# A change to a kernel

A Trainium2 kernel in Tile for eight cores. Each change is traced through the code before it is run; then its result is given, and at the end why.

## The inputs

From the reference program:

~~~python
D_MODEL = 1024
BATCH = 1
SEQ = 512
DEPTH = 2
GRID_W = 64
CTX_LEN = 256
N_BRANCH = 4
BRANCH_W = D_MODEL // 2
CONV_W = 3
MLSTM_HEADS = 4
MLSTM_HD = BRANCH_W // MLSTM_HEADS
MLSTM_CHUNK = 64
POOL_WINDOWS = (2, 4, 8, 16)
POOL_GW = BRANCH_W // len(POOL_WINDOWS)
ATT_HEAD_DIM = 64
ATT_Q_HEADS = BRANCH_W // ATT_HEAD_DIM
ATT_KV_HEADS = 2
ATT_WINDOW = 128
ATT_BLOCK = 128
ROPE_BASE = 10000.0
SC_W = BRANCH_W
D_FF = 2816
EPS = 1e-6
SPLITS = (BRANCH_W, BRANCH_W, BRANCH_W, BRANCH_W, 4 * MLSTM_HEADS,
          BRANCH_W,
          ATT_Q_HEADS * ATT_HEAD_DIM, ATT_KV_HEADS * ATT_HEAD_DIM, ATT_KV_HEADS * ATT_HEAD_DIM,
          SC_W, SC_W, SC_W,
          N_BRANCH * D_MODEL)
IN_WIDTH = sum(SPLITS)
kernel_name = 'hybrid_mlstm_pool_swa_conv_diffusion_block'
_drawn_inputs = setup_float32
def setup_float32(seed: int = 0) -> dict:
    key = jax.random.key(0)
    ks = jax.random.split(key, 20)
    D = D_MODEL
    nrm = lambda k, shape, s: jax.random.normal(k, shape, jnp.float32) * s
    x = nrm(ks[0], (BATCH, SEQ, D), 1.0)
    c = nrm(ks[1], (BATCH, D), 1.0)
    ctx = nrm(ks[2], (BATCH, CTX_LEN, D), 1.0)
    c_ctx = nrm(ks[3], (D,), 1.0)
    w_mod = nrm(ks[4], (DEPTH, D, 6 * D), 0.5 * D ** -0.5)
    b_mod = nrm(ks[5], (DEPTH, 6 * D), 0.01)
    norm_g = 1.0 + nrm(ks[6], (DEPTH, 4, D), 0.05)
    w_in = nrm(ks[7], (DEPTH, D, IN_WIDTH), D ** -0.5)
    mlstm_qk_conv = nrm(ks[8], (DEPTH, CONV_W, 2 * BRANCH_W), CONV_W ** -0.5)
    in_bias = nrm(ks[9], (DEPTH, 2, MLSTM_HEADS), 0.1)
    f_bias = jnp.linspace(3.0, 6.0, MLSTM_HEADS)[None, None] + nrm(ks[10], (DEPTH, 2, MLSTM_HEADS), 0.1)
    mlstm_gate_bias = jnp.concatenate([in_bias, f_bias], axis=1)
    pool_w = nrm(ks[11], (DEPTH, len(POOL_WINDOWS), POOL_GW, POOL_GW), POOL_GW ** -0.5)
    pool_scale = 1.0 + nrm(ks[12], (DEPTH, BRANCH_W), 0.05)
    attn_sink = nrm(ks[13], (DEPTH, ATT_Q_HEADS), 0.5)
    sconv_w = nrm(ks[14], (DEPTH, CONV_W, SC_W), CONV_W ** -0.5)
    w_branch = nrm(ks[15], (DEPTH, N_BRANCH, BRANCH_W, D), BRANCH_W ** -0.5)
    w_out = nrm(ks[16], (DEPTH, D, D), D ** -0.5)
    ffn_up = nrm(ks[17], (DEPTH, D, 2 * D_FF), D ** -0.5)
    ffn_conv = nrm(ks[18], (DEPTH, CONV_W, 2 * D_FF), CONV_W ** -0.5)
    ffn_down = nrm(ks[19], (DEPTH, D_FF, D), D_FF ** -0.5)
    return {'x': x, 'c': c, 'ctx': ctx, 'c_ctx': c_ctx, 'w_mod': w_mod, 'b_mod': b_mod, 'norm_g': norm_g,
            'w_in': w_in, 'mlstm_qk_conv': mlstm_qk_conv, 'mlstm_gate_bias': mlstm_gate_bias,
            'pool_w': pool_w, 'pool_scale': pool_scale, 'attn_sink': attn_sink, 'sconv_w': sconv_w,
            'w_branch': w_branch, 'w_out': w_out, 'ffn_up': ffn_up, 'ffn_conv': ffn_conv, 'ffn_down': ffn_down}
def setup_float32(seed=0):
    import zlib
    import numpy as np
    out = dict(_drawn_inputs(seed))
    spreads = {}
    factors = {}
    for name, (base, spread) in spreads.items():
        noise = np.random.default_rng([zlib.crc32(name.encode()), seed]).standard_normal(out[name].shape)
        drawn = base * np.exp(spread * noise) if base else spread * noise
        out[name] = jnp.asarray(drawn.astype(out[name].dtype))
    for name, factor in factors.items():
        out[name] = (out[name] * factor).astype(out[name].dtype)
    return out
def setup_inputs():
    return {k: jnp.asarray(v).astype(jnp.bfloat16) for k, v in setup_float32(0).items()}
~~~

## The kernel

This version passes the check below. Parts that the changes do not touch are left out, as marked.

~~~python
import numpy as np
import ml_dtypes
from concourse import bass, mybir
BF = mybir.dt.bfloat16
F32 = mybir.dt.float32
AF = mybir.ActivationFunctionType
OP = mybir.AluOpType
AX = mybir.AxisListType
GROUPS = [list(range(8))]
NEG = -1.0e30
EPS = 1e-6
SHARD8 = ("core_a", "core_b", "hbm")
def input_shard_spec():
    return {
        "x": (None, SHARD8, None),
        "ctx": (None, SHARD8, None),
    }
def _tables():
    bf = ml_dtypes.bfloat16
    i = np.arange(128)
    ident = np.eye(128, dtype=np.float32)
    perm = np.zeros((128, 128), np.float32)
# ... lines 23 to 40 left out
    for g, w in enumerate((2, 4, 8, 16)):
        hf = w // 2
        def band(sblk, tblk, nblk):
            T = nblk * 128
            s = sblk * 128 + i[:, None]
            tt = tblk * 128 + i[None, :]
            lo = np.clip(tt - hf, 0, T)
            hi = np.clip(tt + hf, 0, T)
            return np.where((s >= lo) & (s < hi), 1.0 / (hi - lo), 0.0) - (s == tt)
# ... lines 50 to 55 left out
def kernel(tc, ins, outs):
# ... lines 57 to 61 left out
    with tc.sbuf_pool(name="wp", bufs=1) as wp, \
# ... lines 63 to 68 left out
        V, S, G, PE = nc.vector, nc.scalar, nc.gpsimd, nc.tensor
        def after(load, gate):
            tc.add_manual_dep(load.ins, gate.ins.name, mybir.DependencyInfo(mybir.DependencyClass.Sync, mybir.DependencyReason.DATA), reason="pace")
            return load
        def gated(load, gate):
            return load if gate is None else after(load, gate)
        def mark():
            return len(nc.cur_bb.bb.instructions)
        def pin(start, eng):
            ins_ = [i for i in nc.cur_bb.bb.instructions[start:] if i.engine == eng]
            for a, b in zip(ins_, ins_[1:]):
                tc.add_manual_dep(b, a.name, mybir.DependencyInfo(mybir.DependencyClass.NoSync, mybir.DependencyReason.DATA), reason="order")
        def mm(out, lhsT, rhs, start, stop):
            return PE.matmul(out, lhsT=lhsT, rhs=rhs, start=start, stop=stop)
        def big():
            return pmm.tile([128, 1024], F32, tag="mm", name="mm")
        def small():
            return psm.tile([128, 512], F32, tag="sm", name="smp")
        ps = nc.sync.partition_id()
        pg = nc.gpsimd.partition_id()
        def wtile(j):
            return wp.tile([128, 1024], BF, tag="W%d" % j, name="W%d" % j)
        def mod_src(l, c0, n):
            return ins["w_mod"][l].rearrange("(k p) f -> p k f", p=128)[:, :, bass.ds(c0, n)]
        def load_mod_early(l, tiles, gate=None):
            ws = []
            for j, t_ in enumerate(tiles):
                w = wtile(t_)
                wv = w[:].rearrange("p (k f) -> p k f", k=4)
                gated(nc.sync.dma_start(out=wv, in_=mod_src(l, ps * 256, 256)[:, 4 * j:4 * j + 4, :]), gate)
                ws += [wv[:, k, :] for k in range(4)]
            return ws
        def load_mod_late(l, gate):
            src = mod_src(l, ps * 512 + 2048, 512)
            ws = []
            for k in range(8):
                w = modl[k][:, 512 * l:512 * l + 512]
                gated(nc.sync.dma_start(out=w, in_=src[:, k, :]), gate)
                ws.append(w)
            return ws
        def load_in(l, gates=None, only=None):
            gates = gates or {}
            src = ins["w_in"][l].rearrange("(k p) f -> p k f", p=128)
            W = {}
            def piece(name, width, parts, early=0):
                w = wp.tile([128, 8, width], BF, tag="w_" + name, name="w_" + name)
                for j, (o, n, c) in enumerate(parts):
                    gate = gates.get(name) if j >= early else None
                    ld = nc.sync.dma_start(out=w[:, :, o:o + n], in_=src[:, :, bass.ds(c, n)])
                    if gate is not None:
                        after(ld, gate)
                W[name] = w
            h, d = ps // 2, ps % 2
            if only is None or "tm" in only:
              piece("tm", 258, [(0, 128, h * 128 + 1024), (128, 1, d * 4 + h + 2048),
                                (129, 64, (ps // 4) * 64 + 3216), (193, 1, d * 4 + h + 2056),
                              (194, 64, ps * 64 + 2064)], 2 if l == 0 else 0)
            if only is None or "q" in only:
              piece("q", 128, [(0, 128, h * 128)])
            if only is None or "k" in only:
              piece("k", 128, [(0, 128, h * 128 + 512)])
            if only is None or "aqk" in only:
              piece("aqk", 128, [(0, 64, ps * 64 + 2576), (64, 64, (ps // 4) * 64 + 3088)])
            if only is None or "pp" in only:
              piece("pp", 128, [(0, 64, ps * 64 + 3856), (64, 64, ps * 64 + 4368)])
            if only is None or "op" in only:
              piece("op", 128, [(0, 64, ps * 64 + 1536), (64, 64, ps * 64 + 3344)])
            if only is not None and "g" not in only:
                return W
            w = wp.tile([128, 8, 512], BF, tag="w_g", name="w_g")
            for i in BR_ORDER:
                ld = nc.sync.dma_start(out=w[:, :, i * 128:i * 128 + 128], in_=src[:, :, bass.ds(ps * 128 + 4880 + i * 1024, 128)])
                if gates.get("g") is not None:
                    after(ld, gates["g"])
            W["g"] = w
            return W
        def load_mix(l, gate, free=(), order=None):
            wb = {}
            srcb = ins["w_branch"][l].rearrange("n (k p) f -> p (n k) f", p=128)
            srco = ins["w_out"][l].rearrange("(k p) f -> p k f", p=128)
            order = order or DN_ORDER
            for j in order:
                w = wtile(j)
                gated(nc.sync.dma_start(out=w[:], in_=srcb[:, j, :] if j < 16 else srco[:, j - 16, :]), None if j in free else gate)
                wb[j] = w
            return {"br": [wb[j] for j in range(16)], "o": [wb[j] for j in range(16, 24)]}
        BR_ORDER = [3, 1, 2, 0]
        DN_ORDER = [12, 13, 14, 15, 4, 5, 6, 7, 8, 9, 10, 11, 0, 1, 2, 3] + list(range(16, 24))
        def load_up(l, gate):
            wu = wp.tile([128, 8, 704], BF, tag="w_up", name="w_up")
            srcu = ins["ffn_up"][l].rearrange("(k p) f -> p k f", p=128)
            for i in range(2):
                gated(nc.sync.dma_start(out=wu[:, :, 352 * i:352 * i + 352], in_=srcu[:, :, bass.ds(ps * 352 + 2816 * i, 352)]), gate)
            return wu
        def load_dn(l, wd, pieces, gate):
            srcd = ins["ffn_down"][l].rearrange("(r f) e -> r f e", r=8)
            for (i, r) in pieces:
                P = 96 if i == 2 else 128
                w = wtile(24 + r if i == 0 else DN_ORDER[i * 8 - 8 + r])
                after(nc.sync.dma_start(out=w[0:P, :], in_=srcd[r, i * 128:i * 128 + P, :]), gate)
                wd[i, r] = w
        rowsA = cp.tile([128, 128], BF, name="rowsA")
        rowsB = cp.tile([128, 128], BF, name="rowsB")
        V.memset(rowsA[:], 0.0)
        cst = cp.tile([128, 1536], BF, name="cst")
# ... lines 174 to 180 left out
        maskE = cp.tile([128, 896], BF, name="maskE")
# ... lines 182 to 184 left out
        prow = cp.tile([1, 8], BF, name="prow")
# ... lines 186 to 192 left out
        identf = cp.tile([128, 128], F32, name="identf")
        V.tensor_copy(identf[:], ident)
        onesb = cp.tile([128, 128], BF, name="onesb")
        V.memset(onesb[:], 1.0)
        epst = cp.tile([128, 1], F32, name="epst")
        V.memset(epst[:], EPS)
        meanb = cp.tile([128, 128], BF, name="meanb")
        V.memset(meanb[:], 1.0 / 1024)
        onec = cp.tile([128, 1], F32, name="onec")
        V.memset(onec[:], 1.0)
        prmA = cp.tile([128, 128], F32, name="prmA")
        prmB = cp.tile([128, 128], F32, name="prmB")
        def flip(rows, prm):
            pt = psm.tile([128, 128], BF, tag="sm", name="ptr")
            PE.transpose(pt[:], rows[:], ident)
            V.tensor_copy(prm[:], pt[:])
        flip(rowsB, prmB)
        normg = prmB[:, 16:80].rearrange("p (l i k) -> p l i k", l=2, i=4)
        def qkc(l, t, a):
            c = 64 + l * 6 + t * 2 + a
            return prmA[:, c:c + 1]
        def fcv(l, t, g, i):
            c = 76 + 12 * i + l * 6 + t * 2 + g
            return prmA[:, c:c + 1]
        def scv(l, t):
            c = 112 + l * 3 + t
            return prmA[64:128, c:c + 1]
        def pscale(l):
            return prmA[:, 118 + l:119 + l]
        bmod = [prmB[:, 80:128], prmA[:, 0:48]]
        pbc = cp.tile([128, 8], F32, name="pbc")
        sink8 = cp.tile([128, 2], F32, name="sink8")
        maskM = cp.tile([128, 896], BF, name="maskM")
        band = cp.tile([128, 5, 128], BF, name="band")
        wpool = cp.tile([64, 2, 128], BF, name="wpool")
        tri = cp.tile([128, 896], BF, name="tri")
        cth = cp.tile([128, 16], F32, name="cth")
        S.activation(cth[:], prmB[:, 0:16], AF.Tanh, scale=0.5)
        dmy = cp.tile([128, 1], F32, name="dmy")
        def preload(func, src):
            if func == AF.Copy:
                return S.copy(dmy[:], src)
            return S.activation(dmy[:], src, func, scale=0.0, bias=epst[:])
        preload(AF.Abs_reciprocal_sqrt, cth[:, 0:1])
        cs1 = cp.tile([128, 16], F32, name="cs1")
        V.scalar_tensor_tensor(cs1[:], cth[:], 1.0, prmB[:, 0:16], OP.add, OP.mult)
        scol = cp.tile([128, 8, 2], BF, name="scol")
# ... lines 240 to 255 left out
        def late_setup(gate):
            gated(nc.sync.dma_start(out=maskM[:], in_=masks_d[bass.ds(1 - ps % 2, 1), :, :].squeeze(0)), gate)
            gated(nc.sync.dma_start(out=cst[:, 128:1536], in_=consts_d[:, 128:1536]), gate)
            gated(nc.sync.dma_start(out=band[:], in_=bands_d[bass.ds(ps // 2, 1), :, :, :].squeeze(0)), gate)
            gated(nc.sync.dma_start(out=wpool[:], in_=ins["pool_w"].rearrange("l g c d -> (g c) l d")[bass.ds(ps * 64, 64), :, :]), gate)
            flip(rowsA, prmA)
            pb = small()
            mm(pb[:, 0:8], onesb[0:1, :], prow[:], True, True)
            V.tensor_copy(pbc[:], pb[:, 0:8])
            for l in range(2):
                V.tensor_scalar(sink8[:, l:l + 1], pbc[:, 4 * l + 2:4 * l + 3], 8.0, None, OP.mult)
        def win(tab, blk, c0, w):
            o = 384 - blk * 128 + c0
            return tab[:, o:o + w]
        def bcast(out, in_, pattern, which):
            kw = {"repeat": pattern} if which == "ag" else {"rearrange": pattern}
            return out, in_, kw
        def exchange(items):
            with tc.collective(replica_groups=GROUPS, shared_outs=[o for o, _, _ in items], sems=len(items)) as cc:
                sems = cc.sems
                incs = []
                for (o, i_, kw), sem in zip(items, sems):
                    incs.append(cc.remote_dma_broadcast_einops(o, i_, remote_sem=sem, **kw))
                for (o, i_, kw), sem, inc in zip(items, sems, incs):
                    cc.wait_inc(sem, inc, acquire=[o])
        def mod_mm(parts, tag):
# ... lines 282 to 290 left out
            loc = cp.tile([128, 2 * nch], F32, tag="modloc" + tag, name="modloc")
            g_ = V.tensor_copy(loc[:], pm[:, 0:2 * nch])
            alls = cp.tile([128, 8, 2 * nch], F32, tag="modall" + tag, name="modall")
            return alls, loc, g_
        def mod_item(alls, loc):
            return bcast(alls[:], loc[:], "R p f -> S p R f", "ag")
        mods = [cp.tile([128, 6, 8, 2], F32, name="modsm%d" % l) for l in range(2)]
        def gb(l, i):
            return normg[:, l, i, :].unsqueeze(2).to_broadcast([128, 8, 2])
        def badd(l, alls, o, a, n, gate):
            md = cp.tile([128, 8, n, 2], F32, tag="mod%d" % n, name="mod")
            b_ = bmod[l][:, a:a + 8 * n].rearrange("p (r i) -> p r i", i=n).unsqueeze(3).to_broadcast([128, 8, n, 2])
            gated(V.tensor_tensor(md[:], alls[:, :, o:o + 2 * n].rearrange("p r (i w) -> p r i w", w=2), b_, OP.add), gate)
            return md[:].rearrange("p r i w -> p (r i) w")
        def mod_early(l, alls, o, gate=None):
            md = badd(l, alls, o, 0, 2, gate)
            g_ = V.scalar_tensor_tensor(mods[l][:, 0], md[:, 8:16, :], 1.0, gb(l, 0), OP.add, OP.mult)
            V.tensor_copy(mods[l][:, 1], md[:, 0:8, :])
            return g_
        def mod_late(l, alls, o, gate=None):
            md = badd(l, alls, o, 16, 4, gate)
            V.tensor_tensor(mods[l][:, 2], md[:, 0:8, :], gb(l, 1), OP.mult)
            V.scalar_tensor_tensor(mods[l][:, 3], md[:, 16:24, :], 1.0, gb(l, 2), OP.add, OP.mult)
            V.tensor_copy(mods[l][:, 4], md[:, 8:16, :])
            V.tensor_tensor(mods[l][:, 5], md[:, 24:32, :], gb(l, 3), OP.mult)
        def mcol(l, j, which, sl, w):
            return mods[l][:, j, sl, which:which + 1].to_broadcast([128, sl.stop - sl.start, w])
        xrX = cp.tile([128, 8, 64], F32, name="xrX")
        xrC = cp.tile([128, 8, 32], F32, name="xrC")
        def rstd_of(sq, w, c):
            st = small()
            for k in range(8):
                mm(st[:, 0:w], meanb[:], sq[:, k, :], k == 0, k == 7)
            rs = t2.tile([128, w], BF, tag="rs%d" % c, bufs=1, name="rs")
            S.activation(rs[:], st[:, 0:w], AF.Abs_reciprocal_sqrt, bias=epst[:])
            return rs
        def bc8(rs, w):
            return rs[:].unsqueeze(1).to_broadcast([128, 8, w])
        def halves(w):
            return [slice(0, 4), slice(4, 8)] if w > 32 else [slice(0, 8)]
        def send_u(u, w, c):
            uT = apool.tile([128, 8, 8, w], BF, tag="uTc" if c else "uTx", name="uT")
            exchange([bcast(uT[:], u[:], "R p k t -> S p k R t", "ag")])
            return uT
        def res_stream(c, src, hs, xr, l, j, which, w, between=None):
            sq = apool.tile([128, 8, w], BF, tag="sqc" if c else "qk0", name="sq")
            mg = apool.tile([128, 8, w], BF, tag="cmg" if c else "nmb", name="mg")
            al = slice(0, 8)
            S.activation(sq[:], src, AF.Square, scale=hs)
            V.scalar_tensor_tensor(mg[:], src, hs, mcol(l, j, which, al, w), OP.mult, OP.mult)
            rs = rstd_of(sq, w, c)
            if between is not None:
                between()
            V.tensor_tensor(mg[:], mg[:], bc8(rs, w), OP.mult)
            return mg
        def u_stream(c, mg, xr, l, j, which, w, func, between=None):
            sq = apool.tile([128, 8, w], BF, tag="sqc" if c else "qk0", name="sq")
            for sl in halves(w):
                V.tensor_tensor(xr[:, sl, :], xr[:, sl, :], mg[:, sl, :], OP.add)
                S.activation(sq[:, sl, :], xr[:, sl, :], AF.Square)
            xa = apool.tile([128, 8, w], BF, tag="cmg" if c else "nmb", name="xa")
            V.tensor_tensor(xa[:], xr, mcol(l, j, which, slice(0, 8), w), OP.mult)
            rs = rstd_of(sq, w, c)
            if between is not None:
                between()
            ub = apool.tile([128, 8, w], BF, tag="cub" if c else "qk1", name="ub")
            V.tensor_tensor(ub[:], xa[:], bc8(rs, w), OP.mult)
            u = apool.tile([128, 8, w], BF, tag="Pc" if c else "Pac", name="u")
            gate = V.tensor_tensor(u[:], ub[:], mcol(l, j + 1, which, slice(0, 8), w), OP.add)
            uT = send_u(u, w, c)
            if func is not None:
                gate = preload(func, u[:, 0, 0:1])
            return uT, gate
        ysA = cp.tile([128, 8, 3, 96], BF, name="ysA")
        V.memset(ysA[64:128, :, 2, :], 0.0)
        ysH = cp.tile([128, 8, 96], BF, name="ysH")
        ka = cp.tile([65, 768], BF, name="ka")
        V.memset(ka[64:65, :], 1.0)
        qa = cp.tile([65, 768], BF, name="qa")
        def rx(ap512):
            return ap512.rearrange("p (r t) -> p r t", r=8)
        def conv3(y, src, l_taps, p0, p1, ctx):
            w0, w2 = l_taps
            V.scalar_tensor_tensor(y[p0:p1, 1:512], src[:, 0:511], w0, y[p0:p1, 1:512], OP.mult, OP.add)
            V.scalar_tensor_tensor(y[p0:p1, 0:511], src[:, 1:512], w2, y[p0:p1, 0:511], OP.mult, OP.add)
            if ctx:
                V.scalar_tensor_tensor(y[p0:p1, 513:768], src[:, 512:767], w0, y[p0:p1, 513:768], OP.mult, OP.add)
                V.scalar_tensor_tensor(y[p0:p1, 512:767], src[:, 513:768], w2, y[p0:p1, 512:767], OP.mult, OP.add)
        def layer(l, first_u, hooks):
# ... lines 380 to 383 left out
            NT = 768 if full else 512
            nblk = 6 if full else 4
            uTx, uTc, gate = first_u
            W, WR = hooks["u"](gate)
            def gemm(pt, w, c0, M, ctx, ks=range(8)):
                if ctx and last:
                    for k in ks:
                        mm(rx(pt[0:M, 512:768]), w[:, k, c0:c0 + M], uTc[:, k], k == 0, k == 7)
                for k in ks:
                    mm(rx(pt[0:M, 0:512]), w[:, k, c0:c0 + M], uTx[:, k], k == 0, k == 7)
                    if ctx and not last:
                        mm(rx(pt[0:M, 512:768]), w[:, k, c0:c0 + M], uTc[:, k], k == 0, k == 7)
            def c6(tag, dt=F32, shape=(128, 6)):
                return sm.tile(list(shape), dt, tag=tag, name=tag)
            tm = apool.tile([128, 6, 258], BF, tag="tm", name="tm")
            gts = sm.tile([128, 6, 2], F32, tag="gts", name="gts")
# ... lines 400 to 422 left out
            def conv_in(nm, a):
                ctx = full or a == 1
                N = 768 if ctx else 512
                pt = big()
                gemm(pt, W[nm], 0, 128, ctx)
                return pt, N, ctx
            def conv_mid(a, st):
                pt, N, ctx = st
                y = t2.tile([128, 768], F32, tag="cy", name="cy")
                S.activation(y[:, 0:N], pt[:, 0:N], AF.Identity, scale=qkc(l, 1, a))
                conv3(y, pt, (qkc(l, 0, a), qkc(l, 2, a)), 0, 128, ctx)
                th = t2.tile([128, 768], BF, tag="cth2", name="cth2")
                S.activation(th[:, 0:N], y[:, 0:N], AF.Tanh, scale=0.5)
                return y, th, N
            def conv_end(a, st):
                y, th, N = st
                o = apool.tile([128, 768], BF, tag="qk%d" % a, name="qkm")
                V.scalar_tensor_tensor(o[:, 0:N], th[:, 0:N], 1.0, y[:, 0:N], OP.add, OP.mult)
                return o
# ... lines 442 to 464 left out
            qkr = apool.tile([128, 768], BF, tag="qkr", name="qkr")
# ... lines 466 to 468 left out
            def gcol(b):
                return (pgx, b) if b < 4 else (pgc, b - 4)
# ... lines 471 to 473 left out
            with tc.high_priority():
                M = c6("M")
                cmax = sm.tile([128, 1], F32, tag="cmax", name="cmax")
                cm0 = sm.tile([128, 1], F32, tag="cm0", name="cm0")
                V.tensor_reduce(cm0[:], pgc[:, 0:256], AX.X, OP.max)
                V.tensor_scalar(cmax[:], cm0[:], 0.0, None, OP.max)
                junk = t2.tile([128, 512], BF, tag="ra", bufs=1, name="junk")
# ... lines 481 to 494 left out
            ra = t2.tile([128, 512], BF, tag="ra", bufs=1, name="ra")
            V.tensor_tensor(ra[:], qkr[:, 0:512], cosT, OP.mult)
            rb = t2.tile([128, 512], BF, tag="rb", bufs=1, name="rb")
# ... lines 498 to 503 left out
            p11 = t2.tile([128, 768], BF, tag="cth2", name="p11")
            S.copy(p11[0:64, 0:NT], ptp[64:128, 0:NT])
            prd = apool.tile([128, 768], BF, tag="prd", name="prd")
# ... lines 507 to 514 left out
            nmb = apool.tile([128, 768], F32, tag="nmb", name="nmb")
# ... lines 516 to 518 left out
            yc = t2.tile([128, 768], F32, tag="cy", name="yc")
# ... lines 520 to 539 left out
            plT = t2.tile([64, 768], BF, tag="cth2", name="plT")
            S.copy(plT[:, 0:NT], ppl[0:64, 0:NT])
            gsend = apool.tile([128, 4, 8, 96], BF, tag="gsend", name="gsend")
            grec = [apool.tile([128, 8, n], BF, tag="grec%d" % i, name="grec") for i in range(4)]
            def gate_chunks(which):
                for i in which:
                    pt = big()
                    for c in range(4):
                        gemm(pt, W["g"], i * 128, 128, full, range(2 * c, 2 * c + 2))
                        if c < 3:
                            yield
                    S.activation(gsend[:, i, :, 0:64], rx(pt[:, 0:512]), AF.Tanh, scale=0.5)
                    if full:
                        S.activation(gsend[:, i, :, 64:96], rx(pt[:, 512:768]), AF.Tanh, scale=0.5)
                    yield
            def gate_send(which, more=()):
                exchange([bcast(grec[i][:], gsend[:, i, :, 0:n], "R p S t -> S p R t", "a2a") for i in which] + list(more))
            chunks = gate_chunks(BR_ORDER[:2])
            def fill(k=1):
                for _ in range(k):
                    if next(chunks, 0) == 0:
                        return
# ... lines 562 to 589 left out
            nmx = sm.tile([128, 6], BF, tag="nmx", name="nmx")
# ... lines 591 to 594 left out
            Pm = apool.tile([128, 6, 512], BF, tag="Pm", name="Pm")
            Pc = apool.tile([128, 2, 256], BF, tag="Pc", name="Pc")
            Pa = apool.tile([128, 6, 512], BF, tag="Pa", name="Pa")
            Pac = apool.tile([128, 2, 256], BF, tag="Pac", name="Pac")
            CS = 128.0 ** -0.5 / 4
# ... lines 600 to 603 left out
            def p_exp(blk):
                dst, s0, sb, q0, N, mask = blk
                e = t2.tile([128, 512], BF, tag="e", name="e")
                nonlocal ge
                if mask is not None:
                    ag = t2.tile([128, 768], F32, tag="cy", name="arg")
                    (G if sb % 2 == 0 else V).tensor_tensor(ag[:, 0:N], nmb[:, q0:q0 + N], mask, OP.add)
                    ge = S.activation(e[:, 0:N], ag[:, 0:N], AF.Exp, bias=g[:, sb:sb + 1])
                else:
                    S.activation(e[:, 0:N], nmb[:, q0:q0 + N], AF.Exp, bias=g[:, sb:sb + 1])
                return e
            def p_mul(blk, e):
                dst, s0, sb, q0, N, mask = blk
                sp = small()
                mm(sp[:, 0:N], kT[:, s0:s0 + 128], qT[:, q0:q0 + N], True, True)
                V.scalar_tensor_tensor(dst, sp[:, 0:N], CS, e[:, 0:N], OP.mult, OP.mult)
            def st_local(kb):
                lo, hi = max(0, kb - 1), min(3, kb + 1)
                wd = (hi - lo + 1) * 128
                sp = small()
                mm(sp[:, 0:wd], ka[:, kb * 128:(kb + 1) * 128], qa[:, lo * 128:(hi + 1) * 128], True, False)
                if kb > 0:
                    mm(sp[:, 0:128], ident, mU, False, kb == 3)
                if kb < 3:
                    mm(sp[:, wd - 128:wd], ident, mL, False, True)
                S.activation(Pa[:, kb, lo * 128:(hi + 1) * 128], sp[:, 0:wd], AF.Exp, scale=0.125)
            def st_ctx(cb, own):
                sp = small()
                if own:
                    mm(sp[:, 0:256], ka[:, 512 + cb * 128:640 + cb * 128], qa[:, 512:768], True, True)
                    S.activation(Pac[:, cb, :], sp[:, 0:256], AF.Exp, scale=0.125)
                else:
                    mm(sp[:], ka[:, 512 + cb * 128:640 + cb * 128], qa[:, 0:512], True, True)
                    S.activation(Pa[:, 4 + cb, :], sp[:], AF.Exp, scale=0.125)
# ... lines 638 to 663 left out
            ytm = apool.tile([128, 6, 192], BF, tag="ytm", name="ytm")
            po = small()
            pov = po[:, 0:nblk * 65].rearrange("p (b c) -> p b c", c=65)
            for nb in range(nblk):
# ... lines 668 to 671 left out
                else:
                    for cb in range(2):
                        mm(pov[:, nb, :], Pac[:, cb, (nb - 4) * 128:(nb - 3) * 128], tm[:, 4 + cb, 129:194], cb == 0, cb == 1)
            dna = c6("dna")
            V.tensor_tensor(dna[:, 0:nblk], pov[:, :, 64], esk[:, 0:nblk], OP.add)
# ... lines 677 to 679 left out
            hb = nblk // 2
            ph = big()
            phv = ph[:].rearrange("p (b f) -> p b f", b=2)[:, :, 0:hb * 129].rearrange("p b (i c) -> p b i c", c=129)
            for tb in range(nblk):
                ov = phv[:, tb // hb, tb % hb, :]
                if tb < 4:
                    for sb in range(6):
                        mm(ov, Pm[:, sb, tb * 128:(tb + 1) * 128], tm[:, sb, 0:129], sb == 0, sb == 5)
                else:
                    for cb in range(2):
                        mm(ov, Pc[:, cb, (tb - 4) * 128:(tb - 3) * 128], tm[:, 4 + cb, 0:129], cb == 0, cb == 1)
            pat = psm.tile([128, 768], BF, tag="sm", name="pat")
            for b in range(nblk):
                PE.transpose(pat[0:64, b * 128:(b + 1) * 128], ytm[:, b, 128:192], ident)
            S.copy(ysA[0:64, :, 1, 0:64], rx(pat[0:64, 0:512]))
            if full:
                S.copy(ysA[0:64, :, 1, 64:96], rx(pat[0:64, 512:768]))
            den = phv[:, :, :, 128]
            def v6(t):
                return t[:, 0:nblk].rearrange("p (b i) -> p b i", b=2)
# ... lines 700 to 706 left out
            ptb = psm.tile([128, 768], BF, tag="sm", name="ptb")
            for b in range(nblk):
                PE.transpose(ptb[:, b * 128:(b + 1) * 128], ytm[:, b, 0:128], ident)
            V.tensor_scalar(ysH[:, :, 0:64], rx(ptb[:, 0:512]), 0.5, None, OP.mult)
            if full:
                V.tensor_scalar(ysH[:, :, 64:96], rx(ptb[:, 512:768]), 0.5, None, OP.mult)
            chunks = gate_chunks(BR_ORDER[2:])
            fill(16)
            yrA = apool.tile([128, 8, 3, n], BF, tag="Pa", name="yrA")
            yrH = apool.tile([128, 8, n], BF, tag="prd", name="yrH")
# ... lines 717 to 730 left out
            ys = apool.tile([128, 16, n], BF, tag="nmb", name="ys")
# ... lines 732 to 737 left out
            of = t2.tile([128, 4, 96], BF, tag="rb", bufs=1, name="of")
# ... lines 739 to 741 left out
            hsum = t2.tile([128, 4, 96], BF, tag="ra", bufs=1, name="hsum")
            gh = V.tensor_tensor(hsum[:, :, 0:n], hp[:, :, 0, :], hp[:, :, 1, :], OP.add)
            V.scalar_tensor_tensor(ys[:, 0:4, :], of[:, :, 0:n], 1.0, hsum[:, :, 0:n], OP.add, OP.mult)
            mg = apool.tile([128, 8, n], BF, tag="qkr", name="mgd")
            def branch_mm(si, bi, pp_):
                c, xr, t0, w = streams[si]
                br = BR_ORDER[bi]
                for k in range(4):
                    for dt_ in range(8):
                        mm(pp_[:, dt_ * w:(dt_ + 1) * w], WR["br"][br * 4 + k][:, dt_ * 128:(dt_ + 1) * 128], ys[:, br * 4 + k, t0:t0 + w],
                           k == 0 and dt_ == 0, k == 3 and dt_ == 7)
            def branch_gate(si, bi, pp_):
                c, xr, t0, w = streams[si]
                acc = mg[:, :, t0:t0 + w]
                if bi == 0:
                    pr_ = acc
                else:
                    pt_ = t2.tile([128, 8, w], BF, tag="prod%d" % si, name="prod")
                    pr_ = pt_[:]
                g_ = V.scalar_tensor_tensor(pr_, grec[BR_ORDER[bi]][:, :, t0:t0 + w], 1.0, pp_[:, 0:8 * w].rearrange("p (d t) -> p d t", t=w), OP.add, OP.mult)
                if bi > 0:
                    V.tensor_tensor(acc, acc, pr_, OP.add)
                return g_
            hooks["late"]()
            m0_ = mark()
            gp0 = None
            for bi in range(4):
                pp_ = small()
                branch_mm(0, bi, pp_)
                gp0 = branch_gate(0, bi, pp_) if gp0 is None else (branch_gate(0, bi, pp_), gp0)[1]
            hooks["merge"](gp0)
            if full:
                load_dn(l, wdn, [(0, r) for r in range(4)], gp0)
            c_, x_, t_, w_ = streams[0]
            preload(AF.Abs_reciprocal_sqrt, mg[:, 7, t_ + w_ - 1:t_ + w_])
            us = []
            hooks["gap"]()
            pws = [small(), None]
            s1t = [big(), big(), small(), small()]
            def w_out(si, dts):
                c, xr, t0, w = streams[si]
                for dt_ in dts:
                    for k in range(8):
                        mm(pws[si][:, dt_ * w:(dt_ + 1) * w], WR["o"][k][:, dt_ * 128:(dt_ + 1) * 128], mg[:, k, t0:t0 + w], k == 0, k == 7)
            def res_mix(si, between=None):
                c, xr, t0, w = streams[si]
                return res_stream(c, pws[si][:, 0:8 * w].rearrange("p (k t) -> p k t", t=w), 0.5, xr, l, 2, int(t0 == 64), w, between)
            def u_mix(si, m_, between=None):
                c, xr, t0, w = streams[si]
                u_, gate = u_stream(c, m_, xr, l, 3, int(t0 == 64), w, None if c else AF.Silu, between)
                us.append(u_)
                return gate
            w_out(0, range(8))
            branch_mm(1, 0, s1t[0])
            rm0 = res_mix(0, lambda: branch_gate(1, 0, s1t[0]))
            branch_mm(1, 1, s1t[1])
            branch_mm(1, 2, s1t[2])
            gc = u_mix(0, rm0, lambda: branch_gate(1, 1, s1t[1]))
            branch_mm(1, 3, s1t[3])
            for bi in range(2, 4):
                branch_gate(1, bi, s1t[bi])
            pin(m_, V.engine)
            load_dn(l, wdn, [(0, r) for r in range(4, 8)] if full else [(1, r) for r in range(4)], gc)
            hooks["gc"](gc)
            pws[1] = small()
            w_out(1, range(8))
            pin(m0_, PE.engine)
            gate2 = u_mix(1, res_mix(1))
            load_dn(l, wdn, [(1, r) for r in range(0 if full else 4, 8)] + [(2, r) for r in range(8)], gate2)
            hooks["ffn"](gate2)
            hsx = apool.tile([128, 3, 8, 64], BF, tag="gsend", name="hsx")
            V.memset(hsx[96:128, 2, :, :], 0.0)
            hsC = apool.tile([128, 8, 3, 32], BF, tag="prd", name="hsC") if full else None
            if not full:
                diag = apool.tile([128, 3, 3, 128], BF, tag="ytm", name="diag")
                for i in range(3):
                    for t_ in range(3):
                        V.tensor_scalar(diag[:, i, t_, :], ident, fcv(l, t_, 0, i), None, OP.mult)
            if full:
                V.memset(hsC[96:128, :, 2, :], 0.0)
            def up(pt, i, gv, P, u):
                for k in range(8):
                    mm(pt, WR["up"][:, k, gv * 352 + i * 128:gv * 352 + i * 128 + P], u[:, k], k == 0, k == 7)
            def conv_up(pt, y, i, gv, P, T):
                S.activation(y[0:P, 0:T], pt[0:P, 0:T], AF.Identity, scale=fcv(l, 1, gv, i)[0:P])
                V.scalar_tensor_tensor(y[0:P, 1:T], pt[0:P, 0:T - 1], fcv(l, 0, gv, i)[0:P], y[0:P, 1:T], OP.mult, OP.add)
                V.scalar_tensor_tensor(y[0:P, 0:T - 1], pt[0:P, 1:T], fcv(l, 2, gv, i)[0:P], y[0:P, 0:T - 1], OP.mult, OP.add)
            PS = (128, 128, 96)
            pts = {}
            if full:
                for i in range(3):
                    P = PS[i]
                    ys_ = []
                    for gv in range(2):
                        pt = small()
                        up(rx(pt[0:P, 0:256]), i, gv, P, us[0])
                        y = t2.tile([128, 256], F32, tag=("e", "cv")[gv], name="fyc")
                        conv_up(pt, y, i, gv, P, 256)
                        ys_.append(y)
                    sl = t2.tile([128, 256], BF, tag="slc", name="slc")
                    S.activation(sl[0:P, :], ys_[0][0:P, :], AF.Silu)
                    gC = V.tensor_tensor(hsC[0:P, :, i, :], rx(sl[0:P, :]), rx(ys_[1][0:P, :]), OP.mult)
                hrC = apool.tile([128, 8, 3, 32], BF, tag="ytm", name="hrC")
                exchange([bcast(hrC[:].rearrange("p r i t -> p r (i t)"), hsC[:].rearrange("p r i t -> p r (i t)"), "R p S f -> S p R f", "a2a")])
            else:
                for i in range(3):
                    if i < 2:
                        pb_ = big()
                        pts[i, 0], pts[i, 1] = pb_[:, 0:512], pb_[:, 512:1024]
                    else:
                        pts[i, 0], pts[i, 1] = small(), small()
                    for gv in range(2):
                        up(rx(pts[i, gv][0:PS[i], 0:512])[:, :, 0:32], i, gv, PS[i], us[0])
            hrecs = []
            for i in range(3):
                P = PS[i]
                ys_ = []
                for gv in range(2):
                    if full:
                        pt = big() if gv == 0 else small()
                        up(rx(pt[0:P, 0:512]), i, gv, P, us[1])
                    else:
                        pt = pts[i, gv]
                        up(rx(pt[0:P, 0:512])[:, :, 32:64], i, gv, P, us[1])
                    if gv == 0:
                        sl = t2.tile([128, 512], BF, tag="cth2", name="sl")
                    if gv == 0 and not full:
                        h_ = t2.tile([128, 512], BF, tag="e", name="hpre")
                        S.copy(h_[0:P, :], pt[0:P, 0:512])
                        y = small()
                        for j_, (o_, i_, w_) in enumerate(((0, 0, 512), (1, 0, 511), (0, 1, 511))):
                            mm(y[0:P, o_:o_ + w_], diag[0:P, i, (1, 0, 2)[j_], 0:P], h_[0:P, i_:i_ + w_], j_ == 0, j_ == 2)
                    else:
                        y = t2.tile([128, 512], F32, tag="cy" if gv == 0 or not full else "cy2", bufs=2 if gv == 0 or not full else 1, name="fy")
                        conv_up(pt, y, i, gv, P, 512)
                    ys_.append(y)
                    if gv == 0:
                        S.activation(sl[0:P, :], y[0:P, :], AF.Silu)
                gx = V.tensor_tensor(hsx[0:P, i, :, :], rx(sl[0:P, :]), rx(ys_[1][0:P, :]), OP.mult)
                if i < 2:
                    hooks["hx"](i, gx)
                hr = apool.tile([128, 8, 64], BF, tag=("tm", "Pm", "Pa")[i], name="hrec%d" % i)
                exchange([bcast(hr[:], hsx[:, i], "R p S t -> S p R t", "a2a")])
                hrecs.append(hr)
            preload(AF.Abs_reciprocal_sqrt, hsx[:, 2, 0, 0:1])
            hooks["hx"](2, preload(AF.Copy, hrecs[2][:, 0, 0:1]))
            pdt = big()
            pds = [pdt[:, 0:512], pdt[:, 512:1024]]
            def down_x(i, dts):
                for dt_ in dts:
                    for r in range(8):
                        mm(pds[1][:, dt_ * 64:(dt_ + 1) * 64], wdn[i, r][0:PS[i], dt_ * 128:(dt_ + 1) * 128], hrecs[i][0:PS[i], r, :],
                           i == 0 and r == 0 and dt_ == 0, i == 2 and r == 7 and dt_ == 7)
            srcx = pds[1].rearrange("p (k t) -> p k t", t=64)
            if full:
                for dt_ in range(8):
                    for i in range(3):
                        for r in range(8):
                            mm(pds[0][:, dt_ * 32:(dt_ + 1) * 32], wdn[i, r][0:PS[i], dt_ * 128:(dt_ + 1) * 128], hrC[0:PS[i], r, i, :], i == 0 and r == 0, i == 2 and r == 7)
                down_x(0, range(3))
                m0 = hooks["res"](pds[0][:, 0:256].rearrange("p (k t) -> p k t", t=32), streams[0])
                down_x(0, range(3, 7))
                hooks["out"](m0, streams[0])
                down_x(0, range(7, 8))
            else:
                down_x(0, range(8))
            down_x(1, range(8))
            down_x(2, range(8))
            hooks["out"](hooks["res"](srcx, streams[1]), streams[1])
        alls0, loc0, g0 = mod_mm([(wmod0, 2)], "e")
        exchange([mod_item(alls0, loc0)])
        W0 = load_in(0, {"tm": g0}, only=("tm",))
        late_params()
        ptx = psm.tile([128, 8, 96], BF, tag="sm", name="ptx")
        for k in range(8):
            PE.transpose(ptx[:, k, :], xin[:, k * 128:(k + 1) * 128], cst[0:96, 0:96])
        uTx0 = apool.tile([128, 8, 8, 64], BF, tag="uTx", name="uTx")
        uTc0 = apool.tile([128, 8, 8, 32], BF, tag="uTc", name="uTc")
# ... lines 920 to 923 left out
        for (c, xr, t0, w) in ((0, xrX, 0, 64), (1, xrC, 64, 32)):
            sq0 = apool.tile([128, 8, w], BF, tag="sqc" if c else "qk0", name="sq")
# ... lines 926 to 928 left out
            xn = apool.tile([128, 8, w], BF, tag="cmg" if c else "nmb", name="xn")
            V.tensor_tensor(xn[:], xr[:], bc8(rs0, w), OP.mult)
            ub0 = apool.tile([128, 8, w], BF, tag="cub" if c else "qk1", name="ub")
            u_ = apool.tile([128, 8, w], BF, tag="Pc" if c else "Pac", name="u")
            V.tensor_tensor(ub0[:], xn[:], sm0[:, 0, :, c:c + 1].to_broadcast([128, 8, w]), OP.mult)
            gu = V.tensor_tensor(u_[:], ub0[:], sm0[:, 1, :, c:c + 1].to_broadcast([128, 8, w]), OP.add)
            gate0 = gu if c == 0 else gate0
            u0s.append((u_, w, c))
        pin(m_, V.engine)
        exchange([bcast(t_[:], u_[:], "R p k t -> S p k R t", "ag") for t_, (u_, w, c) in zip((uTx0, uTc0), u0s)])
        preload(AF.Exp, u0s[1][0][:, 0, 0:1])
        warm = small()
        warmsrc = W0["tm"][:].rearrange("p k f -> p (k f)")
        for _ in range(8):
            mm(warm[:], u0s[0][0][:, 0:2, :].rearrange("p k t -> p (k t)"), warmsrc[:, 0:512], True, True)
        box = {}
        modl = []
        def u0(gate):
            W0.update(load_in(0, {"q": gate}, only=("q",)))
            gated(nc.sync.dma_start(out=maskE[:], in_=masks_d[bass.ds(ps % 2, 1), :, :].squeeze(0)), gate)
            W0.update(load_in(0, {"k": gate}, only=("k",)))
            late_setup(gate)
            W0.update(load_in(0, {m: gate for m in ("aqk", "pp", "op")}, only=("aqk", "pp", "op")))
            W0.update(load_in(0, {"g": gate}, only=("g",)))
            modl.extend(wtile(24 + k) for k in range(8))
            box["wl0"] = load_mod_late(0, gate)
            WR = load_mix(0, gate)
            box["we"] = load_mod_early(1, (32, 33), gate)
            box["wl1"] = load_mod_late(1, gate)
            WR["up"] = load_up(0, gate)
            return W0, WR
        def tm0(gate):
            V.tensor_scalar(tri[:], maskE[:], -1.0, None, OP.is_ge)
        def mid0():
            box["m0"] = mod_mm([(box["wl0"], 4)], "l0")[:2]
            return [mod_item(*box["m0"])]
        def late0():
            mod_late(0, box["m0"][0], 0)
        def gap0():
            box["m1"] = mod_mm([(box["we"], 2), (box["wl1"], 4)], "l1")[:2]
        def ffn0(gate):
            exchange([mod_item(*box["m1"])])
            mod_early(1, box["m1"][0], 0, gate)
            mod_late(1, box["m1"][0], 4, gate)
        def hx0(i, gate):
            names = ((), ("aqk",), ("pp", "op"))[i]
            if names:
                box["W1"].update(load_in(1, {m: gate for m in names}, only=names))
        def merge0(gate):
            box["W1"] = load_in(1, {m: gate for m in ("tm", "q")}, only=("tm", "q"))
        def gc0(gate):
            box["W1"].update(load_in(1, {"k": gate}, only=("k",)))
        first = []
        def res0(src, stream):
            c, xr, t0, w = stream
            return res_stream(c, src, 1.0, xr, 0, 5, int(t0 == 64), w)
        def out0(m_, stream):
            c, xr, t0, w = stream
            first.extend(u_stream(c, m_, xr, 1, 0, int(t0 == 64), w, None if c else AF.Exp))
        layer(0, (uTx0, uTc0, gate0), {"u": u0, "tm": tm0, "mid": mid0, "gap": gap0, "late": late0, "merge": merge0, "gc": gc0, "ffn": ffn0, "hx": hx0, "res": res0, "out": out0})
        first1 = (first[2], first[0], first[3])
        def u1(gate):
            box["W1"].update(load_in(1, {"g": gate}, only=("g",)))
            WR = load_mix(1, gate, free=())
            WR["up"] = load_up(1, gate)
            return box["W1"], WR
        def nop(*a):
            return ()
        def res1(src, stream):
            box["src"] = src
        layer(1, first1, {"u": u1, "tm": nop, "mid": nop, "gap": nop, "late": nop, "merge": nop, "gc": nop, "ffn": nop, "hx": nop, "res": res1, "out": nop})
        xb = apool.tile([128, 8, 64], BF, tag="qk1", name="xb")
        mgf = res_stream(0, box["src"], 1.0, xrX[:], 1, 5, 0, 64)
        for sl in halves(64):
            V.tensor_tensor(xb[:, sl, :], xrX[:, sl, :], mgf[:, sl, :], OP.add)
        items = []
        for hh in range(2):
            po = psm.tile([64, 512], BF, tag="sm", name="po")
            for k in range(4):
                PE.transpose(po[:, k * 128:(k + 1) * 128], xb[:, 4 * hh + k, :], ident)
            fin = apool.tile([64, 512], BF, tag=("Pc", "Pac")[hh], name="fin")
            (V.tensor_copy if hh == 0 else S.copy)(fin[:], po[:])
            allf = apool.tile([64, 8, 512], BF, tag=("uTx", "gsend")[hh], name="allf%d" % hh)
# ... lines 1012 to 1016 left out
~~~

## The check

Each version is built for the chip and then run in the instruction-level simulator with its race detector on. The run must end, and the outputs must be finite and agree with the reference within bounds. A version can fail by a data race, a semaphore race, a deadlock, NaN or inf, wrong values, a read of memory that it has not written, or a refusal by the build. The simulator fills memory that was never written with NaN and refuses most reads of bytes that still belong to an earlier tile. Tile gives a tile its slot at its first write; tiles of one tag take their slots in the order in which the code first writes them, while other ready work may be reordered; a deadlock over slots is found when the kernel is built. The race detector takes semaphore waits and drains, with what follows from them, as order. Queue order serves between TensorE's matmuls and transposes, except in the row-tile case below; on another engine it does not order a compute instruction's write after an earlier compute instruction's read, whatever the distance. It also counts as data races, when nothing orders them, two engines on one PSUM bank and 32-partition quadrant, reads included; two matmuls from different row tiles of one tiling mode into one bank and quadrant; and two Pool instructions in which different Q7 cores both read or both write the same 16 partitions, the cores being counted from each operand's start partition. A wait on an engine's compute instruction covers its earlier compute instructions. Most reads of SBUF or PSUM bytes last written under another tensor's name are refused, padding included.

## Change 1, to the kernel above

~~~diff
--- before.py
+++ after.py
@@ -770,14 +770,13 @@
                 branch_mm(0, bi, pp_)
                 gp0 = branch_gate(0, bi, pp_) if gp0 is None else (branch_gate(0, bi, pp_), gp0)[1]
             hooks["merge"](gp0)
-            if full:
-                load_dn(l, wdn, [(0, r) for r in range(4)], gp0)
             c_, x_, t_, w_ = streams[0]
             preload(AF.Abs_reciprocal_sqrt, mg[:, 7, t_ + w_ - 1:t_ + w_])
             us = []
-            hooks["gap"]()
+            s1t = [big(), big(), small(), small()]
             pws = [small(), None]
-            s1t = [big(), big(), small(), small()]
+            branch_mm(1, 0, s1t[0])
+            branch_gate(1, 0, s1t[0])
             def w_out(si, dts):
                 c, xr, t0, w = streams[si]
                 for dt_ in dts:
@@ -786,27 +785,49 @@
             def res_mix(si, between=None):
                 c, xr, t0, w = streams[si]
                 return res_stream(c, pws[si][:, 0:8 * w].rearrange("p (k t) -> p k t", t=w), 0.5, xr, l, 2, int(t0 == 64), w, between)
+            def up(pt, i, gv, P, u):
+                for k in range(8):
+                    mm(pt, WR["up"][:, k, gv * 352 + i * 128:gv * 352 + i * 128 + P], u[:, k], k == 0, k == 7)
+            PS = (128, 128, 96)
+            pts = {}
+            def first_up(j):
+                i, gv = divmod(j, 2)
+                if full:
+                    pts[i, gv] = (big() if i == 0 else small())[:, 0:256]
+                    up(rx(pts[i, gv][0:PS[i], :]), i, gv, PS[i], us[0])
+                else:
+                    if i < 2 and gv == 0:
+                        pb_ = big()
+                        pts[i, 0], pts[i, 1] = pb_[:, 0:512], pb_[:, 512:1024]
+                    elif i == 2:
+                        pts[i, gv] = small()
+                    up(rx(pts[i, gv][0:PS[i], 0:512])[:, :, 0:32], i, gv, PS[i], us[0])
             def u_mix(si, m_, between=None):
                 c, xr, t0, w = streams[si]
                 u_, gate = u_stream(c, m_, xr, l, 3, int(t0 == 64), w, None if c else AF.Silu, between)
                 us.append(u_)
                 return gate
             w_out(0, range(8))
-            branch_mm(1, 0, s1t[0])
-            rm0 = res_mix(0, lambda: branch_gate(1, 0, s1t[0]))
+            rm0 = res_mix(0, lambda: branch_gate(1, 1, s1t[1]))
             branch_mm(1, 1, s1t[1])
             branch_mm(1, 2, s1t[2])
-            gc = u_mix(0, rm0, lambda: branch_gate(1, 1, s1t[1]))
+            gc = u_mix(0, rm0, lambda: branch_gate(1, 2, s1t[2]))
             branch_mm(1, 3, s1t[3])
-            for bi in range(2, 4):
-                branch_gate(1, bi, s1t[bi])
+            branch_gate(1, 3, s1t[3])
+            hooks["gap"]()
             pin(m_, V.engine)
-            load_dn(l, wdn, [(0, r) for r in range(4, 8)] if full else [(1, r) for r in range(4)], gc)
-            hooks["gc"](gc)
+            load_dn(l, wdn, [(int(last), r) for r in range(8 if full else 4)], gc)
             pws[1] = small()
             w_out(1, range(8))
+            first_up(0)
+            rm1 = res_mix(1)
+            first_up(1)
+            first_up(2)
+            gate2 = u_mix(1, rm1)
+            first_up(3)
+            first_up(4)
+            first_up(5)
             pin(m0_, PE.engine)
-            gate2 = u_mix(1, res_mix(1))
             load_dn(l, wdn, [(1, r) for r in range(0 if full else 4, 8)] + [(2, r) for r in range(8)], gate2)
             hooks["ffn"](gate2)
             hsx = apool.tile([128, 3, 8, 64], BF, tag="gsend", name="hsx")
@@ -819,22 +840,16 @@
                         V.tensor_scalar(diag[:, i, t_, :], ident, fcv(l, t_, 0, i), None, OP.mult)
             if full:
                 V.memset(hsC[96:128, :, 2, :], 0.0)
-            def up(pt, i, gv, P, u):
-                for k in range(8):
-                    mm(pt, WR["up"][:, k, gv * 352 + i * 128:gv * 352 + i * 128 + P], u[:, k], k == 0, k == 7)
             def conv_up(pt, y, i, gv, P, T):
                 S.activation(y[0:P, 0:T], pt[0:P, 0:T], AF.Identity, scale=fcv(l, 1, gv, i)[0:P])
                 V.scalar_tensor_tensor(y[0:P, 1:T], pt[0:P, 0:T - 1], fcv(l, 0, gv, i)[0:P], y[0:P, 1:T], OP.mult, OP.add)
                 V.scalar_tensor_tensor(y[0:P, 0:T - 1], pt[0:P, 1:T], fcv(l, 2, gv, i)[0:P], y[0:P, 0:T - 1], OP.mult, OP.add)
-            PS = (128, 128, 96)
-            pts = {}
             if full:
                 for i in range(3):
                     P = PS[i]
                     ys_ = []
                     for gv in range(2):
-                        pt = small()
-                        up(rx(pt[0:P, 0:256]), i, gv, P, us[0])
+                        pt = pts[i, gv]
                         y = t2.tile([128, 256], F32, tag=("e", "cv")[gv], name="fyc")
                         conv_up(pt, y, i, gv, P, 256)
                         ys_.append(y)
@@ -843,15 +858,6 @@
                     gC = V.tensor_tensor(hsC[0:P, :, i, :], rx(sl[0:P, :]), rx(ys_[1][0:P, :]), OP.mult)
                 hrC = apool.tile([128, 8, 3, 32], BF, tag="ytm", name="hrC")
                 exchange([bcast(hrC[:].rearrange("p r i t -> p r (i t)"), hsC[:].rearrange("p r i t -> p r (i t)"), "R p S f -> S p R f", "a2a")])
-            else:
-                for i in range(3):
-                    if i < 2:
-                        pb_ = big()
-                        pts[i, 0], pts[i, 1] = pb_[:, 0:512], pb_[:, 512:1024]
-                    else:
-                        pts[i, 0], pts[i, 1] = small(), small()
-                    for gv in range(2):
-                        up(rx(pts[i, gv][0:PS[i], 0:512])[:, :, 0:32], i, gv, PS[i], us[0])
             hrecs = []
             for i in range(3):
                 P = PS[i]
@@ -975,25 +981,23 @@
             if names:
                 box["W1"].update(load_in(1, {m: gate for m in names}, only=names))
         def merge0(gate):
-            box["W1"] = load_in(1, {m: gate for m in ("tm", "q")}, only=("tm", "q"))
-        def gc0(gate):
-            box["W1"].update(load_in(1, {"k": gate}, only=("k",)))
+            box["W1"] = load_in(1, {m: gate for m in ("tm", "q", "k")}, only=("tm", "q", "k"))
         first = []
+        def nop(*a):
+            return ()
         def res0(src, stream):
             c, xr, t0, w = stream
             return res_stream(c, src, 1.0, xr, 0, 5, int(t0 == 64), w)
         def out0(m_, stream):
             c, xr, t0, w = stream
             first.extend(u_stream(c, m_, xr, 1, 0, int(t0 == 64), w, None if c else AF.Exp))
-        layer(0, (uTx0, uTc0, gate0), {"u": u0, "tm": tm0, "mid": mid0, "gap": gap0, "late": late0, "merge": merge0, "gc": gc0, "ffn": ffn0, "hx": hx0, "res": res0, "out": out0})
+        layer(0, (uTx0, uTc0, gate0), {"u": u0, "tm": tm0, "mid": mid0, "gap": gap0, "late": late0, "merge": merge0, "gc": nop, "ffn": ffn0, "hx": hx0, "res": res0, "out": out0})
         first1 = (first[2], first[0], first[3])
         def u1(gate):
             box["W1"].update(load_in(1, {"g": gate}, only=("g",)))
             WR = load_mix(1, gate, free=())
             WR["up"] = load_up(1, gate)
             return box["W1"], WR
-        def nop(*a):
-            return ()
         def res1(src, stream):
             box["src"] = src
         layer(1, first1, {"u": u1, "tm": nop, "mid": nop, "gap": nop, "late": nop, "merge": nop, "gc": nop, "ffn": nop, "hx": nop, "res": res1, "out": nop})
~~~

### Trace

1. The diff, hunk by hunk.
   - Stream-0 tail: the early `load_dn` of `(0, r)`, r 0..3, goes. `hooks["gap"]()` moves down. `s1t` is created before `pws`, and `branch_mm(1, 0, s1t[0])` with its `branch_gate` is issued at once. Tags "mm" and "sm".
   - New definitions: `up`, `PS`, `pts` move up, and `first_up(j)` is added, writing `pts[i, gv]` in big or small tiles.
   - Mix sequence: the `between` callbacks shift from branches 0 and 1 to branches 1 and 2, while `branch_mm(1, 1)` and `(1, 2)` keep their places. The gate of branch 3 stands alone. `load_dn` takes one list under `gc`. Six `first_up` calls are interleaved with `res_mix(1)` and `u_mix(1)`.
   - FFN: the context loop takes `pts[i, gv]`, and the `else` block that filled `pts` goes.
   - Hooks: the "k" load joins `merge0`, `gc0` becomes `nop`, and `nop` is defined earlier.

2. Hooks first. `"gc": nop` is used in the call of `layer(0, ...)`, and `def nop` now stands above that call, so the name exists. `hooks["gc"](gc)` is no longer called anywhere. The "k" tile of layer 1 goes into `box["W1"]` in `merge0`, before `hx0` updates that dictionary and before `layer(1, ...)` reads it. Its slot "w_k" is last read by layer 0's `gemm` with `W["k"]`, well before the merge. The question of a lost weight closes on `only=("tm", "q", "k")`.

3. `load_dn`. With `full` the list is `(0, 0..7)`, then under `gate2` `(1, 0..7)` and `(2, 0..7)`: 24 pieces, as `down_x` and the context loop index `wdn[i, r]`. Otherwise `int(last)` should be 1, giving `(1, 0..3)`, then `(1, 4..7)` and `(2, 0..7)`. The `(0, r)` pieces of that layer have to be issued elsewhere, as before; the printed old code also issued none for that case here. For `full`, the destination is `wtile(24 + r)`, the tags that `modl` held. `gap0` reads those through `box["wl1"]`, and it now comes before the load in code order, so the reads precede the replacement. No piece is lost or doubled.

4. `first_up`. For `full`, j = 0 and 1 give (0,0) and (0,1) in big tiles; j = 2..5 give (1,0), (1,1), (2,0), (2,1) in small ones. `us[0]` is filled by `us.append(u_)` inside `u_mix(0, ...)`, which runs before `first_up(0)`. `P` is `PS[i]`, 128, 128, 96, and the output `rx(pts[...][0:P, :])` is 8 by 32 columns, the 256 that `conv_up` reads. For the other case, j = 0 takes one big tile for i = 0, j = 2 one for i = 1, j = 4 and 5 take small tiles; columns 0:32 of each row group of 64 are written, and `up` for `us[1]` later writes 32:64. Each is its own group with `k == 0` as start. By the Trainium skill's PSUM page a start clears the has-written bits of the bank and not its data, so the finished first half stays.

5. PSUM slots. The pool `bufs` lie in omitted lines. By first write, for `full`, the "sm" order after the `pp_` tiles of stream 0 runs: `pws[0]`, `st` of `res_mix(0)`, `s1t[2]`, `st` of `u_mix(0)`, `s1t[3]`, whatever `mod_mm` takes, `pws[1]`, `st`, `pts[1,0]`, `st`, then three more `pts`. At the end four `pts` tiles are live for `full`; the context loop reads them one after another without asking for a new small tile until the loop over stream 1. In "mm", `s1t[0]` and `s1t[1]` are followed by two big tiles. A deadlock would need more live tiles than slots. The old `else` block kept two big and two small tiles alive through the same point, and the `full` count of four small is the same as the four-deep `pp_` loop could use at most. No cycle can be shown from the printed lines; `mod_mm` is partly left out, so its share is not judged.

6. Branch 0 of stream 1. `branch_mm(1, 0, s1t[0])` writes the big tile's columns 0 to 8w, at most 512, one bank. `branch_gate(1, 0, s1t[0])` then sets `acc = mg[:, :, t0:t0+w]` for stream 1. The writer comes before the reader, and stream 1's columns of `mg` are disjoint from those `w_out(0)` reads. Fine.

7. Branch 1 of stream 1. The new line is `rm0 = res_mix(0, lambda: branch_gate(1, 1, s1t[1]))`. When does the callback run? `res_mix` passes it to `res_stream`, which does
   `rs = rstd_of(sq, w, c)`, `if between is not None: between()`,
   and only then the final `V.tensor_tensor(mg...)` and `return mg`. So the callback is executed during the call, not later. The next line after the call is `branch_mm(1, 1, s1t[1])`.
   Instruction order at this point: `branch_mm(1, 0)`, gate 0, `w_out(0)`, Square, `mg`, the eight `st` matmuls, `rs`, then gate 1 reading `pp_[:, 0:8 * w]` of `s1t[1]`, then the 32 matmuls that write it.

8. Does anything else write `s1t[1]` first? It is made by the second `big()` in `s1t = [big(), big(), small(), small()]`, a fresh tile under tag "mm". Its only writer is `branch_mm(1, 1, s1t[1])`; `s1t[0]` is a separate tile. In the old order the callback of `res_mix(0)` was gate 0, after `branch_mm(1, 0)`, and gate 1 ran in `u_mix(0)` after `branch_mm(1, 1)`. The shift of one in the callbacks was made without moving the matmul up. So the VectorE gate reads a tile with no earlier write, and dependency tracking in code order gives it no write to wait for; the later matmuls would instead be held behind this read.

9. Can a reordering rescue it? `pin(m_, V.engine)` and `pin(m0_, PE.engine)` tie instructions on each engine in code order, and the read-then-write dependency on `s1t[1]` places `branch_mm(1, 1)` after the gate. No schedule puts the write first. The tile has no slot at the time of the read, since a slot is given at the first write; the bytes that any address would yield are an earlier tile's or unwritten.

10. Remaining callbacks. `branch_mm(1, 2, s1t[2])` precedes `u_mix(0, rm0, ...)`, whose callback reads `s1t[2]`: writer first. `branch_mm(1, 3, s1t[3])` precedes `branch_gate(1, 3, ...)`. Both are sound, and only branch 1 is reversed. Layer 0 and layer 1 both run this code, so the fault is met in layer 0.

11. Weighing. The read of `s1t[1]` before its only write is certain on every schedule. The possible slot questions of step 5 are weaker and unproven. How the fault surfaces is the remaining doubt: as a read of unwritten or foreign bytes, or as a complaint or stall of the build over a tile that has no slot when it is read. The forecast is a failure by a read of memory not yet written.

Verdict before the run: it reads memory that it has not written, or goes out of bounds (chance of passing: 3 in 100).

### Result

The version read memory that it had not written, or went out of bounds.

~~~text
concourse.bass_interp.WorkerFailure: Worker process crashed during simulation: 1 (exit code 1), 2 (exit code 1), 3 (exit code 1), 4 (exit code 1), 5 (exit code 1), 6 (exit code 1), 7 (exit code 1), 8 (exit code 1)
Worker 1 raised RuntimeError: Attempt to read data for psum tensor mm_1236 (id: 67) accessed memory that's potentially conflicting with
- mm_1032 (line 84, id: 61)
~~~

## Trying a fix

Steps 7 to 9 found this. The refused read on worker 1 is of mm_1236 (id 67), `s1t[1]`; mm_1032 (id 61), made at line 84 in `big()`, is the earlier tile conflicting with it. The repair must put `branch_mm(1, 1, s1t[1])` before its gate.

~~~diff
--- before.py
+++ after.py
@@ -809,6 +809,6 @@
                 return gate
             w_out(0, range(8))
+            branch_mm(1, 1, s1t[1])
             rm0 = res_mix(0, lambda: branch_gate(1, 1, s1t[1]))
-            branch_mm(1, 1, s1t[1])
             branch_mm(1, 2, s1t[2])
             gc = u_mix(0, rm0, lambda: branch_gate(1, 2, s1t[2]))
~~~

Each of the four stream-1 gates now follows its matmuls, and the shifted callbacks stay. The matmuls need only `ys` and the weights, so the pinned TensorE order gains no cycle. The remaining risk is what the first fault hid: slots for the six `first_up` tiles, four of them small when `full`, and the moved `gap` hook, whose `mod_mm` is partly left out. The gates there drain without later small tiles, so a pass is likely. Chance of passing: 80 in 100.

The patched version passed the check.

The pass confirms that gate 1 needed its matmuls first; the patched version was not run on a chip. The slots were not a risk that "the first fault hid": a deadlock over slots is found when the kernel is built, and the failing version had been built and was being simulated. The pass adds that the order of the patch has no such deadlock either. The patch cures the fault and keeps the shifted callbacks. It gives up one placement: under `pin(m0_, PE.engine)` the 32 matmuls now precede the `st` matmuls of `res_mix(0)`. "need only `ys` and the weights" leaves out the "mm" slot of `s1t[1]`. That `mod_mm` fits was a guess at left-out lines.

## Why change 1 failed

The rule comes from the check: most reads of bytes that still belong to an earlier tile are refused, this one among them, and a tile gets its slot at its first write. In the kernel before the change, the callback of `res_mix(0)` was gate 0, after `branch_mm(1, 0, s1t[0])`, and gate 1 waited for `u_mix`.

By the code a chip would be harmed (not run): old PSUM content would be gated and added into `mg`, which `w_out(1, range(8))` consumes.

The trace in hindsight. The forecast was right, by the real cause. Steps 7 and 8 decided it, and both hold. Step 5's comparison with the "four-deep `pp_` loop" was a guess, since the pool `bufs` and part of `mod_mm` are left out; step 3 likewise left the layer-1 `(0, r)` loads to unprinted lines. The result settles the doubt of step 11: the kernel built, and the simulator refused the read rather than the build stalling. The patched version differs from the failing one only in the place of `branch_mm(1, 1, s1t[1])`, so the slot and load questions of steps 5 and 3 bring no failure in the check.

To carry over. When callbacks that run inside a call are shifted to the next tile, check for each one that the instruction writing that tile stands in the issued order before the point where the callback runs, be it ahead of the call or inside it.
